# A change to a kernel

A Trainium2 kernel in Tile for eight cores. Each change is traced through the code before it is run; then its result is given, and at the end why.

## The inputs

From the reference program:

~~~python
D_MODEL = 1024
BATCH = 1
SEQ = 512
DEPTH = 2
CTX_LEN = 256
GRID_W = 64
N_BRANCH = 3
BRANCH_W = D_MODEL // 2
RET_HEADS = 4
RET_DK = BRANCH_W // RET_HEADS
DIFF_HEADS = 4
DIFF_DV = BRANCH_W // DIFF_HEADS
DIFF_DQK = DIFF_DV // 2
MLP_GROUPS = 4
MLP_GW = BRANCH_W // MLP_GROUPS
CHUNK = 128
RET_CHUNK = 128
Q_BLOCK = 128
ROPE_BASE = 10000.0
EPS = 1e-6
KV_SIZES = (BRANCH_W, BRANCH_W, BRANCH_W, BRANCH_W)
REST_SIZES = (BRANCH_W,) * 7 + (N_BRANCH * D_MODEL,)
IN_SIZES = KV_SIZES + REST_SIZES
KV_COLS = 4 * BRANCH_W
IN_COLS = KV_COLS + 7 * BRANCH_W + N_BRANCH * D_MODEL
kernel_name = "hybrid_retention_gmlp_diffattn_prefix_dit"
_drawn_inputs = setup_float32
def setup_float32(seed: int = 0) -> dict:
    key = jax.random.key(0)
    ks = jax.random.split(key, 16)
    f32 = jnp.float32
    nrm = jax.random.normal
    x = nrm(ks[0], (BATCH, SEQ, D_MODEL), f32)
    c = nrm(ks[1], (BATCH, D_MODEL), f32)
    ctx = nrm(ks[2], (BATCH, CTX_LEN, D_MODEL), f32)
    c_ctx = nrm(ks[3], (D_MODEL,), f32)
    w_mod = nrm(ks[4], (DEPTH, D_MODEL, 3 * D_MODEL), f32) * (0.5 * D_MODEL ** -0.5)
    b_mod = 0.02 * nrm(ks[5], (DEPTH, 3 * D_MODEL), f32)
    g_pre = 1.0 + 0.05 * nrm(ks[6], (DEPTH, D_MODEL), f32)
    g_post = 1.0 + 0.05 * nrm(ks[7], (DEPTH, D_MODEL), f32)
    w_in = nrm(ks[8], (DEPTH, D_MODEL, IN_COLS), f32) * (D_MODEL ** -0.5)
    base = jnp.log(2.0 ** (5.0 + jnp.arange(RET_HEADS, dtype=f32)) - 1.0)
    ret_decay_logit = base[None, None, :] + 0.1 * nrm(ks[9], (DEPTH, 2, RET_HEADS), f32)
    mlp_w_s = nrm(ks[10], (DEPTH, MLP_GROUPS, CHUNK, CHUNK), f32) * (CHUNK ** -0.5)
    mlp_b_s = 1.0 + 0.1 * nrm(ks[11], (DEPTH, MLP_GROUPS, CHUNK), f32)
    diff_lambda_q = 0.1 * nrm(ks[12], (DEPTH, 2, DIFF_DQK), f32)
    diff_lambda_k = 0.1 * nrm(ks[13], (DEPTH, 2, DIFF_DQK), f32)
    w_branch_out = nrm(ks[14], (DEPTH, N_BRANCH, BRANCH_W, D_MODEL), f32) * (BRANCH_W ** -0.5)
    w_out = nrm(ks[15], (DEPTH, D_MODEL, D_MODEL), f32) * (D_MODEL ** -0.5)
    return {"x": x, "c": c, "ctx": ctx, "c_ctx": c_ctx, "w_mod": w_mod, "b_mod": b_mod,
            "g_pre": g_pre, "g_post": g_post, "w_in": w_in, "ret_decay_logit": ret_decay_logit,
            "mlp_w_s": mlp_w_s, "mlp_b_s": mlp_b_s, "diff_lambda_q": diff_lambda_q,
            "diff_lambda_k": diff_lambda_k, "w_branch_out": w_branch_out, "w_out": w_out}
def setup_float32(seed=0):
    import zlib
    import numpy as np
    out = dict(_drawn_inputs(seed))
    spreads = {}
    factors = {'g_post': 2.762, 'diff_lambda_q': 2.672, 'diff_lambda_k': 8.0}
    for name, (base, spread) in spreads.items():
        noise = np.random.default_rng([zlib.crc32(name.encode()), seed]).standard_normal(out[name].shape)
        drawn = base * np.exp(spread * noise) if base else spread * noise
        out[name] = __import__('jax').numpy.asarray(drawn.astype(out[name].dtype))
    for name, factor in factors.items():
        out[name] = (out[name] * factor).astype(out[name].dtype)
    return out
def setup_inputs():
    return {k: jnp.asarray(v).astype(jnp.bfloat16) for k, v in setup_float32(0).items()}
~~~

## The kernel

This version passes the check below. Parts that the changes do not touch are left out, as marked.

~~~python
import math
import numpy as np
import ml_dtypes
import concourse.bass as bass
from concourse import mybir
from concourse.kernels.custom_comms.operand import get_peer_info
from concourse.libnrt import ArmIdentity
from concourse.replica_groups import logical_to_physical_core_id
BF = mybir.dt.bfloat16
F32 = mybir.dt.float32
ACT = mybir.ActivationFunctionType
OP = mybir.AluOpType
AX = mybir.AxisListType
# ... lines 14 to 33 left out
    rope = np.zeros((2, 128, 4, 384), np.float32)
    rope[:, :, 0, 256:] = 1.0
    rope[:, :, 2, 256:] = 1.0
    sv = np.zeros((2, 128, 8), np.float32)
# ... lines 38 to 43 left out
        sv[s] = np.array([s, 1 - s, 256 + 128 * s, 512 - 128 * s, 128 + 384 * s, 640 - 384 * s, 0, 0])
# ... lines 45 to 49 left out
    diff = (np.arange(256)[None, :] - i[:, None]).astype(np.float32)
    bf = ml_dtypes.bfloat16
    return rope.reshape(2, 128, -1).astype(bf), sv, mats.astype(bf), diff
def kernel(tc, ins, outs):
    nc = tc.nc
    rope_np, sv_np, mats_np, diff_np = _tables()
    rope_d = nc.inline_tensor(rope_np, name="rope_tab")
    sv_d = nc.inline_tensor(sv_np, name="s_tab")
    mats_d = nc.inline_tensor(mats_np, name="mat_tab")
    diff_d = nc.inline_tensor(diff_np, name="diff_tab")
    V, S, G, T = nc.vector, nc.scalar, nc.gpsimd, nc.tensor
# ... lines 61 to 69 left out
    ):
# ... lines 71 to 80 left out
        with tc.manual_schedule(engines={mybir.EngineType.PE, mybir.EngineType.DVE, mybir.EngineType.Activation, mybir.EngineType.Pool, mybir.EngineType.SP}), tc.collective(replica_groups=GROUPS, shared_outs=shared, sems=13) as cc:
            (sem_mod0, sem_mod1, sem_kv0, sem_kv1, sem_st0, sem_st1,
# ... lines 83 to 90 left out
            def group_send(src_of, dst_of, sem):
                for arm, lg, pa in arms():
                    near, far, fmask = [], [], 0
                    for qd in range(4):
                        p = pa(2 * qd + (lg & 1))
                        info = get_peer_info(arm.pa, p)
                        piece = ([src_of(qd)], [bass.Dst(dst_of(lg >> 1), rid=p.rid, pnc=p.pnc, write_sem=sem.sem)])
# ... lines 98 to 120 left out
            def final_fill():
                for arm, lg, pa in arms():
                    if lg:
                        p = pa(lg)
                        for sem in (sem_f0, sem_f1):
                            for _ in range(4):
                                cc.remote_sem_update(sem, pid=p.pnc, routing_id=p.rid, dma_engine_mask=0xFFFF)
            wm = {}
            def load_wm(l):
                wm[l] = wp.tile([128, 8, 384], BF, name="wm", tag="wm")
# ... lines 131 to 171 stand in the diff
                                      reason="few loads in flight")
                chain.append(ins_)
# ... lines 174 to 181 stand in the diff
                wv[l] = wp.tile([128, 8, 2, 128], BF, name="w_v", tag="w_v", bufs=1)
                load_blk(wv[l][:, :, 0, :], l, "rv")
                load_blk(wv[l][:, :, 1, :], l, "dv")
# ... lines 185 to 190 stand in the diff
                for b in ("mu", "mg"):
                    wqk[l][b] = wp.tile([128, 8, 128], BF, name=f"w_{b}", tag=f"w_{b}", bufs=1)
                    load_blk(wqk[l][b][:], l, b)
                for b in range(3):
                    wl[l, b] = wp.tile([128, 8, 256], BF, name=f"w_l{b}", tag=f"w_l{b}", bufs=1)
# ... lines 196 to 198 left out
            def load_out(l):
                wbo[l], wou[l] = [], []
                for b in range(3):
                    t = wp.tile([128, 4, 1024], BF, name=f"w_bo{b}", tag=f"w_bo{b}", bufs=1)
                    for h in range(2):
                        throttled(nc.sync.dma_start(
                            out=t[:, 2 * h:2 * h + 2, :],
                            in_=ins["w_branch_out"][l, b].rearrange("(k p) c -> p k c", p=128)[:, 2 * h:2 * h + 2, :]))
                    wbo[l].append(t)
                t = wp.tile([128, 8, 1024], BF, name="w_out", tag="w_out", bufs=1)
                for h in range(4):
                    throttled(nc.sync.dma_start(
# ... lines 211 to 222 stand in the diff
            V.memset(warm[:], 0.0)
            lns = cp.tile([128, 1], F32, name="lns")
            LNS = math.log(128.0 ** -0.5)
            SCL = 128.0 ** -0.5
# ... lines 227 to 231 left out
            def keep_warm(n):
                pw = pp.tile([128, 256], F32, name="pj", tag="pj")
                for _ in range(n):
                    T.matmul(pw[:], lhsT=warm[:, 0:128], rhs=warm[:], start=True, stop=True)
# ... lines 236 to 239 left out
            labs = cp.tile([128, 4], F32, name="labs")
            V.tensor_tensor(labs[:], lab[:], lgx[:], OP.max)
# ... lines 242 to 254 stand in the diff
            V.tensor_scalar(csb[:], cs[:], 0.5, None, OP.mult)
            psc_ = pp.tile([128, 64], BF, name="pj", tag="pj")
            T.transpose(psc_[:, 0:16], csb[:], ident[0:16, 0:16])
            scT = cp.tile([128, 16], BF, name="scT")
# ... lines 259 to 261 left out
            psg_ = pp.tile([128, 64], BF, name="pj", tag="pj")
            T.transpose(psg_[:, 0:38], grow[0:38, :], ident[0:38, 0:38])
            gT = cp.tile([128, 38], F32, name="gT")
            V.tensor_copy(gT[:], psg_[:, 0:38])
# ... lines 266 to 277 stand in the diff
                mv = modall[l][:].rearrange("p r (j v) -> p (r j) v", v=2)
                g = cp.tile([128, 2, 8], F32, name=f"gsx{l}")
                for v in range(2):
                    V.scalar_tensor_tensor(g[:, v, :], mv[:, 8:16, v], 1.0, gT[:, l * 8:l * 8 + 8], OP.add, OP.mult)
                gsx[l] = g
                return mv
            def post_gain(l, mv):
                gg = cp.tile([128, 2, 8], F32, name=f"ggc{l}")
# ... lines 286 to 311 stand in the diff
                sc = cp.tile([128, 16], F32, name=f"msc{l}")
                def col(i):
                    return sc[:, i:i + 1]
                V.tensor_scalar(col(0), f, sv[:, 0:1], None, OP.mult)
# ... lines 316 to 324 left out
                M = ap.tile([128, 6, 256], BF, name=f"Mx{l}", tag="Mx")
                Mx[l] = M
                S.activation(M[:, 3, :], dif[:], ACT.Exp, scale=col(2), bias=col(5))
                S.activation(M[:, 4, :], dif[:], ACT.Exp, scale=col(2), bias=col(7))
                yield
                for jt in range(2):
                    w1 = tp.tile([128, 256], F32, name="mw", tag="mw")
# ... lines 332 to 348 stand in the diff
            rs0 = cp.tile([128, 4], F32, name="rs0")
            for t in (0, 1, 2):
                jk = ap.tile([128, 1024], F32, name="z", tag="z") if t == 1 else ap.tile([128, 1024], BF, name="junk", tag="xnf")
                if t == 1:
                    V.scalar_tensor_tensor(jk[:], xt[:, t, :], 1.0, xt[:, t, :], OP.mult, OP.mult, accum_out=ss0[:, t:t + 1])
                else:
                    S.activation(jk[:], xt[:, t, :], ACT.Square, accum_out=ss0[:, t:t + 1])
            for t in range(3):
                V.tensor_scalar(rs0[:, t:t + 1], ss0[:, t:t + 1], 1.0 / 1024, EPS, OP.mult, OP.add)
# ... lines 358 to 381 stand in the diff
                dprod = tp.tile([128, 256], F32, name="mw", tag="mw")
                G.tensor_tensor(dprod[:], dlam[:, 0, :], dlam[:, 1, :], OP.mult)
                dsum = cp.tile([128, 4], F32, name="dsum")
                V.tensor_reduce(dsum[:], dprod[:].rearrange("p (a b) -> p a b", b=64), AX.X, OP.add)
                dexp = cp.tile([128, 4], F32, name="dexp")
                S.activation(dexp[:], dsum[:], ACT.Exp)
                for l in range(2):
                    V.scalar_tensor_tensor(lam[:, l:l + 1], dexp[:, 2 * l:2 * l + 1], lam_init[l], dexp[:, 2 * l + 1:2 * l + 2], OP.add, OP.subtract)
                yield
            wsT = cp.tile([128, 2, 128], BF, name="wsT")
            def spatial():
                psw = pp.tile([128, 2, 128], BF, name="pj", tag="pj")
                for l in range(2):
# ... lines 395 to 401 stand in the diff
                    while tasks and len(active) < window:
                        active.append(tasks.pop(0))
                    for g in list(active):
                        try:
# ... lines 406 to 418 stand in the diff
                nt = ntile[l]
                kvo = ap.tile([128, 1536], BF, name=f"kvo{l}", tag="kvo")
                rqT = ap.tile([128, 384], BF, name=f"rqT{l}", tag="rqT")
                dqT = ap.tile([128, 384], BF, name=f"dqT{l}", tag="dqT")
                sg = ap.tile([128, 3, 256], BF, name=f"sg{l}", tag="sg")
                mvb = ap.tile([128, 3, 128], BF, name=f"mvb{l}", tag="mvb")
                st = ap.tile([128, nt, 6], F32, name=f"st{l}")
                osend = ap.tile([128, 4, 3, ntok[l]], BF, name=f"osend{l}", tag="osend")
                gsend = ap.tile([128, 4, 6, ntok[l]], BF, name=f"gsend{l}", tag="gsend")
                def proj(ps_, wk, ctx, k0=0, k1=8):
                    n = 384 if ctx else 256
                    for k in range(k0, k1):
                        T.matmul(ps_[:, 0:n], lhsT=wk(k), rhs=h[:, k, 0:n], start=(k == 0), stop=(k == 7))
# ... lines 432 to 446 stand in the diff
                def values(t):
                    ps_ = pp.tile([128, 256], F32, name="pj", tag="pj")
# ... lines 449 to 471 stand in the diff
                    yield
                def spread(fn, src, dst, br):
                    fn(dst[:, :, br, 0:64], src[:, 0:256].rearrange("p (a b) -> p a b", a=4), 0)
                    if full:
                        fn(dst[:, :, br, 64:96], src[:, 256:384].rearrange("p (a b) -> p a b", a=4), 1)
                ug = ap.tile([128, 384], BF, name=f"ug{l}", tag="ug")
                ub = ap.tile([128, 384], BF, name=f"ub{l}", tag="ub")
# ... lines 479 to 494 stand in the diff
                    j = kt % 3
                    rsrc[kt] = (buf[:, j * 128:(j + 1) * 128], buf[:, 768 + 256 * j:896 + 256 * j],
                                buf[:, 384 + j * 128:512 + j * 128], buf[:, 896 + 256 * j:1024 + 256 * j])
                ret_c1, ret_c2 = 1.0 / (128 * 0.25), EPS / 0.25
                on = ap.tile([128, 2, 3, 128], BF, name=f"on{l}", tag="on")
                rss = ap.tile([128, 12], F32, name=f"rss{l}", tag="rss")
                A = ap.tile([128, 6, 256], BF, name=f"A{l}", tag="A")
                Ac = ap.tile([128, 2, 128], BF, name="Ac") if full else None
                def ret_own():
# ... lines 504 to 532 stand in the diff
                    V.tensor_scalar(rss[:, 3 + t:4 + t], rss[:, t:t + 1], ret_c1, ret_c2, OP.mult, OP.add)
                    rsqrt(rss[:, 6 + t:7 + t], rss[:, 3 + t:4 + t], 1)
                    yield
                    V.scalar_tensor_tensor(on[:, 0, t, :], ps_[:], rss[:, 6 + t:7 + t], sg[:, t, 0:128], OP.mult, OP.mult)
# ... lines 537 to 539 left out
                def diff(t):
                    nk = 384 if t < 2 else 128
# ... lines 542 to 558 stand in the diff
                    V.tensor_tensor(pm[0][:, :, 0:nk], pm[0][:, :, 0:nk], pm[1][:, :, 0:nk], OP.subtract)
                    V.tensor_scalar(c(6), c(2), c(2), dc2, OP.mult, OP.mult)
                    yield
                    pst = pp.tile([128, 6, 128], BF, name="pj", tag="pj")
                    kts = list(range(6)) if t < 2 else [2, 5]
# ... lines 564 to 575 stand in the diff
                    V.tensor_scalar(c(8), c(7), dc1, c(6), OP.mult, OP.add)
                    rsqrt(c(9), c(8), 1)
                    yield
# ... lines 579 to 581 left out
                def mix():
# ... lines 583 to 587 left out
                    for t in range(nt):
                        V.tensor_scalar(vn[:, t, :], mvb[:, t, :], mva[:, t, 0:1], mva[:, t, 3:4], OP.subtract, OP.mult)
                    yield
                    pss = pp.tile([128, 384], F32, name="pj", tag="pj")
                    for t in range(nt):
                        T.matmul(pss[:, t * 128:(t + 1) * 128], lhsT=vn[:, t, :], rhs=wsT[:, l, :], start=True, stop=True)
                    yield
                    spb = tp.tile([128, 384], BF, name="spb", tag="spb", bufs=1)
                    V.tensor_tensor(spb[:, 0:nq].rearrange("p (t i) -> p t i", i=128), pss[:, 0:nq].rearrange("p (t i) -> p t i", i=128),
                                    bs[:, l, :].unsqueeze(1).to_broadcast([128, nt, 128]), OP.add)
                    spread(lambda d, s_, i: V.scalar_tensor_tensor(
                        d, s_, 0.5, ug[:, 256 * i:256 * i + (128 if i else 256)].rearrange("p (a b) -> p a b", a=4), OP.mult, OP.mult),
                        spb, osend, 1)
# ... lines 601 to 614 stand in the diff
                        for t in range(nt):
                            T.transpose(pst[:, t * 128:(t + 1) * 128], on[:, i, t, :], ident)
                        if i:
# ... lines 618 to 637 stand in the diff
                n = ntok[l]
                yT = ap.tile([128, 2, 4, n], BF, name=f"yT{l}", tag="yT")
                P = ap.tile([128, 8, 384], BF, name=f"P{l}", tag="hT")[:].rearrange("p k t -> p (k t)")[:, 0:24 * n].rearrange("p (a b t) -> p a b t", a=4, b=6)
                pst = {}
# ... lines 642 to 645 left out
                                two = pp.tile([128, 2, 512], F32, name="sc", tag="sc", bufs=2)
                            ps_ = two[:, b % 2, 0:4 * n].rearrange("p (c t) -> p c t", c=4)
                        else:
                            ps_ = pp.tile([128, 4, n], F32, name="pj", tag="pj")[:]
# ... lines 650 to 659 left out
                for hf in (0, 1):
                    pv = P[:, 2 * hf:2 * hf + 2].rearrange("p a b t -> p (a b t)")
                    V.tensor_tensor(pv, pv, grecv[l][:, 2 * hf:2 * hf + 2].rearrange("p a b t -> p (a b t)"), OP.mult)
                    pb = P[:, 2 * hf:2 * hf + 2].rearrange("p a (b h) t -> p a b (h t)", h=2)
# ... lines 664 to 679 stand in the diff
                for h in range(2):
# ... lines 681 to 692 stand in the diff
            for h in merge(0, xres, x1):
                if xn1 is None:
                    xn1 = ap.tile([128, 1024], BF, name="xn1", tag="xnf")
                    mv1 = gains(1)
# ... lines 697 to 702 left out
            psh = pp.tile([128, 8, 96], BF, name="pj", tag="pj")
# ... lines 704 to 707 left out
            for v, (a, b) in enumerate(((0, 64), (64, 96))):
                V.tensor_tensor(hm[:, :, a:b], psh[:, :, a:b], gsx[1][:, v, :].unsqueeze(2).to_broadcast([128, 8, b - a]), OP.mult)
# ... lines 710 to 727 stand in the diff
                final_send(h, xf[:, h * 512:(h + 1) * 512], (sem_f0, sem_f1)[h])
# ... lines 729 to 734 left out
~~~

## The check

Each version is built for the chip and then run in the instruction-level simulator with its race detector on. The run must end, and the outputs must be finite and agree with the reference within bounds. A version can fail by a data race, a semaphore race, a deadlock, NaN or inf, wrong values, a read of memory that it has not written, or a refusal by the build. The simulator fills memory that was never written with NaN and refuses most reads of bytes that still belong to an earlier tile. Tile gives a tile its slot at its first write; tiles of one tag take their slots in the order in which the code first writes them, while other ready work may be reordered; a deadlock over slots is found when the kernel is built.

## Change 1, to the kernel above

~~~diff
--- before.py
+++ after.py
@@ -131,41 +131,51 @@
                 for h in range(2):
                     nc.sync.dma_start(out=wm[l][:, 4 * h:4 * h + 4, :],
                                       in_=ins["w_mod"][l].rearrange("(k p) c -> p k c", p=128)[:, 4 * h:4 * h + 4, :])
+            sync = nc.sync.dma_start
+            crow = cp.tile([16, 128], BF, name="crow")
+            sync(out=crow[0:8, :], in_=ins["c"][0].rearrange("(k p) -> k p", p=128))
+            sync(out=crow[8:16, :], in_=ins["c_ctx"].rearrange("(k p) -> k p", p=128))
             load_wm(0)
             rdl = cp.tile([128, 4], BF, name="rdl")
             S.dma_start(out=rdl[:], in_=ins["ret_decay_logit"].rearrange("l t h -> (l t h)").partition_broadcast(128))
-            crow = cp.tile([16, 128], BF, name="crow")
-            S.dma_start(out=crow[0:8, :], in_=ins["c"][0].rearrange("(k p) -> k p", p=128))
-            S.dma_start(out=crow[8:16, :], in_=ins["c_ctx"].rearrange("(k p) -> k p", p=128))
             mats = cp.tile([128, 3, 128], BF, name="mats")
             S.dma_start(out=mats[:], in_=mats_d[:, :, :])
             ident = mats[:, 0, :]
+            grow = cp.tile([64, 128], BF, name="grow")
+            S.dma_start(out=grow[32:38, :], in_=ins["b_mod"].rearrange("l (k p) -> (l k) p", p=128))
+            sync(out=grow[0:16, :], in_=ins["g_pre"].rearrange("l (k p) -> (l k) p", p=128))
+            sync(out=grow[16:32, :], in_=ins["g_post"].rearrange("l (k p) -> (l k) p", p=128))
             xt = ap.tile([128, 3, 1024], BF, name="xt", tag="xt")
-            nc.sync.dma_start(out=xt[:, 0:2, :], in_=ins["x"][0].rearrange("(t p) d -> p t d", p=128))
-            nc.sync.dma_start(out=xt[:, 2, :], in_=ins["ctx"][0])
-            grow = cp.tile([64, 128], BF, name="grow")
-            S.dma_start(out=grow[0:16, :], in_=ins["g_pre"].rearrange("l (k p) -> (l k) p", p=128))
-            S.dma_start(out=grow[16:32, :], in_=ins["g_post"].rearrange("l (k p) -> (l k) p", p=128))
-            S.dma_start(out=grow[32:38, :], in_=ins["b_mod"].rearrange("l (k p) -> (l k) p", p=128))
+            for t in range(2):
+                sync(out=xt[:, t, :], in_=ins["x"][0, 128 * t:128 * t + 128, :])
+            sync(out=xt[:, 2, :], in_=ins["ctx"][0])
+            dif = cp.tile([128, 256], F32, name="dif")
+            sync(out=dif[:], in_=diff_d[:, :])
             sv = cp.tile([128, 8], F32, name="sv")
-            nc.sync.dma_start(out=sv[:], in_=sv_d[bass.ds(s, 1), :, :].rearrange("a p n -> p (a n)"))
-            dif = cp.tile([128, 256], F32, name="dif")
-            S.dma_start(out=dif[:], in_=diff_d[:, :])
+            sync(out=sv[:], in_=sv_d[bass.ds(s, 1), :, :].rearrange("a p n -> p (a n)"))
             rope = cp.tile([128, 4, 384], BF, name="rope")
             dlam = cp.tile([128, 2, 256], BF, name="dlam")
             wsr = cp.tile([128, 2, 128], BF, name="wsr")
             bs = cp.tile([128, 2, 128], BF, name="bs")
             def load_rest():
-                nc.sync.dma_start(out=rope[:], in_=rope_d[bass.ds(s, 1), :, :].rearrange("a p (n t) -> p (a n) t", t=384))
-                S.dma_start(out=dlam[:, 0, :], in_=ins["diff_lambda_q"].rearrange("l t h -> (l t h)").partition_broadcast(128))
-                S.dma_start(out=dlam[:, 1, :], in_=ins["diff_lambda_k"].rearrange("l t h -> (l t h)").partition_broadcast(128))
-                S.dma_start(out=wsr[:], in_=ins["mlp_w_s"].rearrange("l g i j -> i (l g) j"))
-                S.dma_start(out=bs[:], in_=ins["mlp_b_s"].rearrange("l g i -> (l g i)").partition_broadcast(128).rearrange("p (l i) -> p l i", l=2))
+                throttled(sync(out=rope[:], in_=rope_d[bass.ds(s, 1), :, :].rearrange("a p (n t) -> p (a n) t", t=384)))
+            def load_small():
+                sync(out=dlam[:, 0, :], in_=ins["diff_lambda_q"].rearrange("l t h -> (l t h)").partition_broadcast(128))
+                sync(out=dlam[:, 1, :], in_=ins["diff_lambda_k"].rearrange("l t h -> (l t h)").partition_broadcast(128))
+                sync(out=wsr[:], in_=ins["mlp_w_s"].rearrange("l g i j -> i (l g) j"))
+                sync(out=bs[:], in_=ins["mlp_b_s"].rearrange("l g i -> (l g i)").partition_broadcast(128).rearrange("p (l i) -> p l i", l=2))
             BLK = {"rk": 0, "rv": 1, "dk": 2, "dv": 3, "rq": 4, "rg": 5, "dq": 6, "dg": 7, "mu": 8, "mv": 9, "mg": 10}
             wqk = [{} for _ in range(2)]
             wv, wg, wl, wbo, wou = {}, {}, {}, {}, {}
             chain = []
+            def after(ins_, other):
+                tc.add_manual_dep(ins_.ins, other.ins.name,
+                                  mybir.DependencyInfo(mybir.DependencyClass.Sync, mybir.DependencyReason.DATA),
+                                  reason="send first")
+            hold = []
             def throttled(ins_):
+                while hold:
+                    after(ins_, hold.pop())
                 if len(chain) >= 3:
                     tc.add_manual_dep(ins_.ins, chain[-3].ins.name,
                                       mybir.DependencyInfo(mybir.DependencyClass.Sync, mybir.DependencyReason.DATA),
@@ -174,8 +184,10 @@
             def load_blk(dst, l, b):
                 throttled(nc.sync.dma_start(
                     out=dst, in_=ins["w_in"][l].rearrange("(k p) c -> p k c", p=128)[:, :, bass.ds(q * 128 + BLK[b] * 512, 128)]))
-            def load_in(l, then=lambda: None):
+            def load_in(l, then=lambda: None, then2=lambda: None):
                 for b in ("rk", "dk"):
+                    if b == "dk":
+                        yield
                     wqk[l][b] = wp.tile([128, 8, 128], BF, name=f"w_{b}", tag=f"w_{b}", bufs=1)
                     load_blk(wqk[l][b][:], l, b)
                 then()
@@ -185,6 +197,7 @@
                 for b in ("rq", "dq"):
                     wqk[l][b] = wp.tile([128, 8, 128], BF, name=f"w_{b}", tag=f"w_{b}", bufs=1)
                     load_blk(wqk[l][b][:], l, b)
+                then2()
                 wg[l] = wp.tile([128, 8, 3, 128], BF, name="w_g", tag="w_g", bufs=1)
                 for i, b in enumerate(("rg", "dg", "mv")):
                     load_blk(wg[l][:, :, i, :], l, b)
@@ -211,12 +224,9 @@
                         out=t[:, 2 * h:2 * h + 2, :],
                         in_=ins["w_out"][l].rearrange("(k p) c -> p k c", p=128)[:, 2 * h:2 * h + 2, :]))
                 wou[l] = t
-            load_in(0, load_rest)
-            xres = ap.tile([96, 1024], BF, name="xres")
-            nc.sync.dma_start(out=xres[0:64], in_=ins["x"][0, bass.ds(q * 64, 64), :])
-            nc.sync.dma_start(out=xres[64:96], in_=ins["ctx"][0, bass.ds(q * 32, 32), :])
-            load_wm(1)
-            load_out(0)
+            early = load_in(0, load_rest, load_small)
+            next(early)
+            dm = cp.tile([128, 4], F32, name="dm")
             mhalf = cp.tile([128, 4], F32, name="mhalf")
             V.memset(mhalf[:], -0.5)
             warm = cp.tile([128, 256], BF, name="warm")
@@ -242,13 +252,13 @@
             lm = cp.tile([128, 4], F32, name="lm")
             V.tensor_scalar(lm[:], lab[:], 0.0, None, OP.max)
             le = cp.tile([128, 4], F32, name="le")
+            S.activation(dm[:], mhalf[:], ACT.Exp)
             S.activation(le[:], labs[:], ACT.Exp, scale=-1.0)
             ct = cp.tile([16, 128], F32, name="ct")
             S.activation(ct[:], crow[:], ACT.Tanh, scale=0.5)
             ll = cp.tile([128, 4], F32, name="ll")
             S.activation(ll[:], le[:], ACT.Ln, bias=1.0)
-            dexp0 = cp.tile([128, 4], F32, name="dexp0")
-            S.activation(dexp0[:], le[:], ACT.Exp)
+            S.activation(dm[:], le[:], ACT.Exp)
             cs = cp.tile([16, 128], F32, name="cs")
             V.scalar_tensor_tensor(cs[:], ct[:], 1.0, crow[:], OP.add, OP.mult)
             csb = cp.tile([16, 128], BF, name="csb")
@@ -266,12 +276,18 @@
             gsx, ggp = {}, {}
             def modulation(l, sem):
                 ml = cp.tile([128, 6], F32, name=f"modloc{l}")
-                psm = [pp.tile([128, 2], F32, name="pj", tag="pj") for j in range(3)]
-                for k in range(8):
-                    for j in range(3):
-                        T.matmul(psm[j][:], lhsT=wm[l][:, k, j * 128:(j + 1) * 128], rhs=scT[:, k::8], start=(k == 0), stop=(k == 7))
+                if l:
+                    psl = pp.tile([128, 6], F32, name="pj", tag="pj")
+                    psm = [psl[:, 2 * j:2 * j + 2] for j in range(3)]
+                else:
+                    psm = [pp.tile([128, 2], F32, name="pj", tag="pj")[:] for j in range(3)]
+                order = [(k, j) for k in range(8) for j in range(3)] if l == 0 else [(k, j) for j in range(3) for k in range(8)]
+                for k, j in order:
+                        T.matmul(psm[j], lhsT=wm[l][:, k, j * 128:(j + 1) * 128], rhs=scT[:, k::8], start=(k == 0), stop=(k == 7))
                 for j in range(3):
-                    V.tensor_scalar(ml[:, 2 * j:2 * j + 2], psm[j][:], gT[:, 32 + 3 * l + j:33 + 3 * l + j], None, OP.add)
+                    last = V.tensor_scalar(ml[:, 2 * j:2 * j + 2], psm[j], gT[:, 32 + 3 * l + j:33 + 3 * l + j], None, OP.add)
+                if l == 0:
+                    hold.append(last)
                 inc = cc.remote_dma_broadcast_einops(modall[l][:], ml[:], remote_sem=sem, repeat="R p f -> S p R f")
                 cc.wait_inc(sem, inc, acquire=[modall[l][:]])
             def gains(l):
@@ -286,26 +302,36 @@
                 for v in range(2):
                     V.tensor_tensor(gg[:, v, :], mv[:, 16:24, v], gT[:, 16 + l * 8:24 + l * 8], OP.mult)
                 ge = tp.tile([128, 8, 96], BF, name="gexp", tag="gexp", bufs=1)
-                G.tensor_copy(ge[:, :, 0:64], gg[:, 0, :].unsqueeze(2).to_broadcast([128, 8, 64]))
-                G.tensor_copy(ge[:, :, 64:96], gg[:, 1, :].unsqueeze(2).to_broadcast([128, 8, 32]))
+                V.tensor_copy(ge[:, :, 0:64], gg[:, 0, :].unsqueeze(2).to_broadcast([128, 8, 64]))
+                V.tensor_copy(ge[:, :, 64:96], gg[:, 1, :].unsqueeze(2).to_broadcast([128, 8, 32]))
+                yield
                 r = ap.tile([96, 1024], BF, name=f"ggp{l}")
+                ggp[l] = r
                 for h in range(2):
                     psr = pp.tile([96, 512], F32, name="pj", tag="pj")
                     for k4 in range(4):
                         T.matmul(psr[:, k4 * 128:(k4 + 1) * 128], lhsT=ge[:, h * 4 + k4, :], rhs=ident, start=True, stop=True)
+                    yield
                     S.copy(r[:, h * 512:(h + 1) * 512], psr[:])
-                ggp[l] = r
-            keep_warm(4)
+            keep_warm(18)
             modulation(0, sem_mod0)
+            for _ in early:
+                pass
+            xres = ap.tile([96, 1024], BF, name="xres")
+            load_wm(1)
+            load_out(0)
+            sync(out=xres[0:64], in_=ins["x"][0, bass.ds(q * 64, 64), :])
+            sync(out=xres[64:96], in_=ins["ctx"][0, bass.ds(q * 32, 32), :])
             idsc = cp.tile([128, 128], BF, name="idsc")
-            G.tensor_scalar(idsc[:], ident, SCL, None, OP.mult)
             rpos = cp.tile([128, 2, 256], F32, name="rpos")
             rneg = cp.tile([128, 2, 256], F32, name="rneg")
-            for jt in range(2):
-                G.tensor_scalar(rpos[:, jt, :], dif[:], -128.0 * jt, 0.0, OP.add, OP.max)
-                G.tensor_tensor(rneg[:, jt, :], rpos[:, jt, :], dif[:], OP.subtract)
-                if jt:
-                    G.tensor_scalar(rneg[:, jt, :], rneg[:, jt, :], 128.0, None, OP.add)
+            def distances():
+                V.tensor_scalar(idsc[:], ident, SCL, None, OP.mult)
+                for jt in range(2):
+                    V.tensor_scalar(rpos[:, jt, :], dif[:], -128.0 * jt, 0.0, OP.add, OP.max)
+                for jt in range(2):
+                    V.tensor_tensor(rneg[:, jt, :], rpos[:, jt, :], dif[:], OP.subtract)
+                V.tensor_scalar(rneg[:, 1, :], rneg[:, 1, :], 128.0, None, OP.add)
             Mx, Mc = {}, {}
             def masks(l):
                 f, b = lg[:, 2 * l:2 * l + 1], lg[:, 2 * l + 1:2 * l + 2]
@@ -332,17 +358,19 @@
                     V.tensor_scalar(w1[:], rneg[:, jt, :], b, None, OP.mult)
                     V.scalar_tensor_tensor(w1[:], rpos[:, jt, :], f, w1[:], OP.mult, OP.add)
                     S.activation(M[:, jt, :], w1[:], ACT.Exp, bias=lns[:])
-                    G.tensor_tensor(M[:, jt, jt * 128:(jt + 1) * 128], M[:, jt, jt * 128:(jt + 1) * 128], idsc[:], OP.add)
+                    yield
+                    V.tensor_tensor(M[:, jt, jt * 128:(jt + 1) * 128], M[:, jt, jt * 128:(jt + 1) * 128], idsc[:], OP.add)
                     yield
                 for kt, o in ((2, 8), (5, 10)):
                     e2 = tp.tile([128, 256], BF, name="mw2", tag="mw2")
                     S.activation(M[:, kt, :], dif[:], ACT.Exp, scale=f, bias=col(o))
                     S.activation(e2[:], dif[:], ACT.Exp, scale=col(4), bias=col(o + 1))
-                    G.tensor_tensor(M[:, kt, :], M[:, kt, :], e2[:], OP.add)
+                    yield
+                    V.tensor_tensor(M[:, kt, :], M[:, kt, :], e2[:], OP.add)
                     yield
                 if l == 0:
                     mc = ap.tile([128, 2, 128], BF, name="Mc")
-                    G.tensor_copy(mc[:, 0, :], M[:, 0, 0:128])
+                    V.tensor_copy(mc[:, 0, :], M[:, 0, 0:128])
                     S.activation(mc[:, 1, :], dif[:, 0:128], ACT.Exp, scale=col(2), bias=col(6))
                     Mc[0] = mc
             ss0 = cp.tile([128, 4], F32, name="ss0")
@@ -358,24 +386,22 @@
                 rsqrt(rs0[:, t:t + 1], rs0[:, t:t + 1], 1)
             for t in range(3):
                 V.tensor_scalar(xt[:, t, :], xt[:, t, :], rs0[:, t:t + 1], None, OP.mult)
+            distances()
             mk0 = masks(0)
             next(mk0)
             keep_warm(16)
             hT = ap.tile([128, 8, 384], BF, name="hT", tag="hT")
-            psx = []
-            for k2 in range(4):
-                pst = pp.tile([128, 2, 384], BF, name="pj", tag="pj")
-                for i in range(2):
-                    for t in range(3):
-                        T.transpose(pst[:, i, t * 128:(t + 1) * 128], xt[:, t, (2 * k2 + i) * 128:(2 * k2 + i + 1) * 128], ident)
-                psx.append(pst)
-            pw = pp.tile([128, 2, 512], F32, name="sc", tag="sc", bufs=2)
-            for _ in range(12):
-                T.matmul(pw[:, 0, 0:256], lhsT=warm[:, 0:128], rhs=warm[:], start=True, stop=True)
+            psx = [pp.tile([128, 4, 256], BF, name="pj", tag="pj") for _ in range(2)]
+            psc_ = pp.tile([128, 8, 128], BF, name="pj", tag="pj")
+            for k in range(8):
+                for t in range(3):
+                    T.transpose(psx[k // 4][:, k % 4, t * 128:(t + 1) * 128] if t < 2 else psc_[:, k, :],
+                                xt[:, t, k * 128:(k + 1) * 128], ident)
+            keep_warm(6)
             mv0 = gains(0)
             for k in range(8):
-                V.tensor_scalar(hT[:, k, 0:256], psx[k // 2][:, k % 2, 0:256], gsx[0][:, 0, k:k + 1], mv0[:, k, 0:1], OP.mult, OP.add)
-                S.activation(hT[:, k, 256:384], psx[k // 2][:, k % 2, 256:384], ACT.Identity, scale=gsx[0][:, 1, k:k + 1], bias=mv0[:, k, 1:2])
+                V.tensor_scalar(hT[:, k, 0:256], psx[k // 4][:, k % 4, :], gsx[0][:, 0, k:k + 1], mv0[:, k, 0:1], OP.mult, OP.add)
+                S.activation(hT[:, k, 256:384], psc_[:, k, :], ACT.Identity, scale=gsx[0][:, 1, k:k + 1], bias=mv0[:, k, 1:2])
             lam_init = [0.8 - 0.6 * math.exp(-0.3 * l) for l in range(2)]
             lam = cp.tile([128, 2], F32, name="lam")
             def lambdas():
@@ -395,7 +421,7 @@
                     T.transpose(psw[:, l, :], wsr[:, l, :], ident)
                 yield
                 V.tensor_copy(wsT[:], psw[:])
-            def run(tasks, window=2, fill=None):
+            def pipe(tasks, window=2, fill=None):
                 tasks = list(tasks)
                 active = []
                 while tasks or active:
@@ -406,13 +432,12 @@
                             next(g)
                         except StopIteration:
                             active.remove(g)
-                    if fill:
-                        for f in fill:
-                            try:
-                                next(f)
-                                break
-                            except StopIteration:
-                                pass
+                    if fill is not None:
+                        next(fill, None)
+                    yield
+            def run(tasks, window=2, fill=None):
+                for _ in pipe(tasks, window, fill):
+                    pass
             def layer(l, h, side):
                 full = l == 0
                 nq = 384 if full else 256
@@ -432,15 +457,17 @@
                 def roped(blk, dst, n, which, scale):
                     ps_ = pp.tile([128, 384], F32, name="pj", tag="pj")
                     proj(ps_, lambda k: wqk[l][blk][:, k, :], n == 384)
+                    yield
                     zc = tp.tile([128, 256], BF, name="zc", tag="zc")
                     S.activation(zc[:], ps_[:, 0:256], ACT.Copy, scale=scale)
                     t1 = tp.tile([128, 256], BF, name="t1", tag="t1")
-                    G.tensor_tensor(t1[:], zc[:], rope[:, 2 * which, 0:256], OP.mult)
+                    V.tensor_tensor(t1[:], zc[:], rope[:, 2 * which, 0:256], OP.mult)
                     if n == 384:
                         S.activation(dst[:, 256:384], ps_[:, 256:384], ACT.Copy, scale=scale)
                     yield
                     p2 = pp.tile([128, 256], F32, name="pj", tag="pj")
                     T.matmul(p2[:], lhsT=mats[:, 1 + which, :], rhs=zc[:], start=True, stop=True)
+                    yield
                     t2 = tp.tile([128, 256], BF, name="t2", tag="t2")
                     V.tensor_tensor(t2[:], p2[:], rope[:, 2 * which + 1, 0:256], OP.mult)
                     V.tensor_tensor(dst[:, 0:256], t1[:], t2[:], OP.add)
@@ -449,23 +476,23 @@
                     for k in range(8):
                         T.matmul(ps_[:], lhsT=h[:, k, t * 128:(t + 1) * 128], rhs=wv[l][:, k, :, :].rearrange("p a b -> p (a b)"),
                                  start=(k == 0), stop=(k == 7))
-                    V.tensor_copy(kvo[:, 768 + 256 * t:1024 + 256 * t], ps_[:])
-                    yield
+                    yield
+                    S.copy(kvo[:, 768 + 256 * t:1024 + 256 * t], ps_[:])
                 def send_kv():
                     pair_send(kvo[:], peer[l][:], (sem_kv0, sem_kv1)[l])
                     cc.wait_inc((sem_kv0, sem_kv1)[l], 16, acquire=[peer[l][:]])
-                    yield
                 def gate(t):
                     ps_ = pp.tile([128, 384], F32, name="pj", tag="pj")
                     for k in range(8):
                         T.matmul(ps_[:], lhsT=h[:, k, t * 128:(t + 1) * 128], rhs=wg[l][:, k, :, :].rearrange("p a b -> p (a b)"),
                                  start=(k == 0), stop=(k == 7))
+                    yield
                     th = tp.tile([128, 256], F32, name="th", tag="th", bufs=1)
                     S.activation(th[:], ps_[:, 0:256], ACT.Tanh, scale=0.5)
+                    S.copy(mvb[:, t, :], ps_[:, 256:384])
+                    yield
                     V.bn_stats(st[:, t, :], ps_[:, 256:384])
-                    S.copy(mvb[:, t, :], ps_[:, 256:384])
                     V.scalar_tensor_tensor(sg[:, t, :], th[:], 1.0, ps_[:, 0:256], OP.add, OP.mult)
-                    yield
                 def send_stats():
                     group_send(lambda qd: st[:], lambda qs: strecv[l][:, qs], (sem_st0, sem_st1)[l])
                     cc.wait_inc((sem_st0, sem_st1)[l], 32, acquire=[strecv[l][:]])
@@ -479,16 +506,17 @@
                 def mlp_u():
                     psu = pp.tile([128, 384], F32, name="pj", tag="pj")
                     proj(psu, lambda k: wqk[l]["mu"][:, k, :], full)
+                    yield
                     S.copy(ub[:, 0:nq], psu[:, 0:nq])
-                    yield
                 def mlp_g():
                     psg = pp.tile([128, 384], F32, name="pj", tag="pj")
                     proj(psg, lambda k: wqk[l]["mg"][:, k, :], full)
+                    yield
                     th = tp.tile([128, 384], F32, name="th4", tag="th4")
                     S.activation(th[:, 0:nq], psg[:, 0:nq], ACT.Tanh, scale=0.5)
+                    yield
                     V.scalar_tensor_tensor(ug[:, 0:nq], th[:, 0:nq], 1.0, psg[:, 0:nq], OP.add, OP.mult)
                     G.tensor_tensor(ug[:, 0:nq], ug[:, 0:nq], ub[:, 0:nq], OP.mult)
-                    yield
                 rsrc = {}
                 for kt in range(6):
                     buf = kvo if kt < 3 else peer[l]
@@ -504,29 +532,31 @@
                     for kt in (0, 1, 2):
                         ps_ = pp.tile([128, 256], F32, name="pj", tag="pj")
                         T.matmul(ps_[:], lhsT=rsrc[kt][0], rhs=rqT[:, 0:256], start=True, stop=True)
+                        yield
                         V.tensor_tensor(A[:, kt, :], ps_[:], Mx[l][:, kt, :], OP.mult)
-                        yield
                 def ret_peer():
                     ps_ = pp.tile([128, 2, 256], F32, name="pj", tag="pj")
                     for i, kt in enumerate((3, 4)):
                         T.matmul(ps_[:, i, :], lhsT=rsrc[kt][0], rhs=rqT[:, 0:256], start=True, stop=True)
+                    yield
                     V.tensor_tensor(A[:, 3:5, :], ps_[:], Mx[l][:, 3:5, :], OP.mult)
-                    yield
                     ps_ = pp.tile([128, 256], F32, name="pj", tag="pj")
                     T.matmul(ps_[:], lhsT=rsrc[5][0], rhs=rqT[:, 0:256], start=True, stop=True)
+                    yield
                     V.tensor_tensor(A[:, 5, :], ps_[:], Mx[l][:, 5, :], OP.mult)
                     if full:
                         ps_ = pp.tile([128, 2, 128], F32, name="pj", tag="pj")
                         for i, kt in enumerate((2, 5)):
                             T.matmul(ps_[:, i, :], lhsT=rsrc[kt][0], rhs=rqT[:, 256:384], start=True, stop=True)
+                        yield
                         V.tensor_tensor(Ac[:], ps_[:], Mc[0][:], OP.mult)
-                    yield
                 def ret_out(t):
                     ps_ = pp.tile([128, 128], F32, name="pj", tag="pj")
                     kts = range(6) if t < 2 else (2, 5)
                     for n, kt in enumerate(kts):
                         lh = A[:, kt, t * 128:(t + 1) * 128] if t < 2 else Ac[:, n, :]
                         T.matmul(ps_[:], lhsT=lh, rhs=rsrc[kt][1], start=(n == 0), stop=(n == len(kts) - 1))
+                    yield
                     jk = tp.tile([128, 128], BF, name="jk", tag="jk")
                     S.activation(jk[:], ps_[:], ACT.Square, accum_out=rss[:, t:t + 1])
                     yield
@@ -542,17 +572,20 @@
                     ko = 384 - nk
                     def c(i):
                         return dss[:, t, i:i + 1]
-                    pm = []
+                    pm, pcs = [], []
                     for m in range(2):
                         psc = pp.tile([128, 2, 512], F32, name="sc", tag="sc", bufs=2)
                         for hb, buf in enumerate((kvo, peer[l])):
                             T.matmul(psc[:, hb, 0:nk], lhsT=dqT[64 * m:64 * m + 64, t * 128:(t + 1) * 128],
                                      rhs=buf[64 * m:64 * m + 64, 384 + ko:768], start=True, stop=True)
-                        V.tensor_reduce(c(m), psc[:, :, 0:nk], AX.XY, OP.max, negate=True)
+                        pcs.append(psc)
+                    yield
+                    for m in range(2):
+                        V.tensor_reduce(c(m), pcs[m][:, :, 0:nk], AX.XY, OP.max, negate=True)
                         p = tp.tile([128, 2, 384], BF, name=f"p{m}", tag=f"p{m}")
-                        S.activation(p[:, :, 0:nk], psc[:, :, 0:nk], ACT.Exp, bias=c(m), accum_out=c(2 + m))
+                        S.activation(p[:, :, 0:nk], pcs[m][:, :, 0:nk], ACT.Exp, bias=c(m), accum_out=c(2 + m))
                         pm.append(p)
-                        yield
+                    yield
                     V.reciprocal(c(4), c(3))
                     V.tensor_scalar(c(5), c(2), lam[:, l:l + 1], c(4), OP.mult, OP.mult)
                     V.tensor_scalar(pm[1][:, :, 0:nk], pm[1][:, :, 0:nk], c(5), None, OP.mult)
@@ -564,12 +597,14 @@
                     for n, kt in enumerate(kts):
                         off = (kt % 3) * 128 if t < 2 else 0
                         T.transpose(pst[:, n, :], pm[0][:, kt // 3, off:off + 128], ident)
+                    yield
                     aT = tp.tile([128, 6, 128], BF, name="aT", tag="aT")
                     S.copy(aT[:, 0:len(kts), :], pst[:, 0:len(kts), :])
                     yield
                     ps_ = pp.tile([128, 128], F32, name="pj", tag="pj")
                     for n, kt in enumerate(kts):
                         T.matmul(ps_[:], lhsT=aT[:, n, :], rhs=rsrc[kt][3], start=(n == 0), stop=(n == len(kts) - 1))
+                    yield
                     jk = tp.tile([128, 128], BF, name="jk", tag="jk")
                     S.activation(jk[:], ps_[:], ACT.Square, accum_out=c(7))
                     yield
@@ -601,14 +636,14 @@
                 def mlog(i):
                     ps_ = pp.tile([128, 384], F32, name="pj", tag="pj")
                     b, hh = i // 2, i % 2
-                    for k0 in (0, 4):
-                        proj(ps_, lambda k: wl[l, b][:, k, hh * 128:(hh + 1) * 128], full, k0, k0 + 4)
-                        if k0:
-                            th = tp.tile([128, 384], F32, name="th4", tag="th4")
-                            S.activation(th[:, 0:nq], ps_[:, 0:nq], ACT.Tanh, scale=0.5)
-                            eng = V if i == 5 else G
-                            spread(lambda d, s_, _: eng.tensor_scalar(d, s_, 1.0, None, OP.add), th, gsend, i)
-                        yield
+                    proj(ps_, lambda k: wl[l, b][:, k, hh * 128:(hh + 1) * 128], full, 0, 4)
+                    yield
+                    proj(ps_, lambda k: wl[l, b][:, k, hh * 128:(hh + 1) * 128], full, 4, 8)
+                    yield
+                    th = tp.tile([128, 384], F32, name="th4", tag="th4")
+                    S.activation(th[:, 0:nq], ps_[:, 0:nq], ACT.Tanh, scale=0.5)
+                    yield
+                    spread(lambda d, s_, _: V.tensor_scalar(d, s_, 1.0, None, OP.add), th, gsend, i)
                 def outs_t():
                     for br, i in ((0, 0), (2, 1)):
                         pst = pp.tile([128, 384], BF, name="pj", tag="pj")
@@ -618,20 +653,23 @@
                             spread(lambda d, s_, _: S.copy(d, s_), pst, osend, br)
                         else:
                             spread(lambda d, s_, _: V.tensor_copy(d, s_), pst, osend, br)
-                        yield
                     group_send(lambda qd: osend[:, qd], lambda qs: orecv[l][:, qs], (sem_o0, sem_o1)[l])
                     cc.wait_inc((sem_o0, sem_o1)[l], 32, acquire=[orecv[l][:]])
                 run([roped("rk", kvo[:, 0:384], 384, 0, 1.0), roped("dk", kvo[:, 384:768], 384, 1, 1.0),
-                     values(0), values(1), values(2)], fill=side[0])
-                run([send_kv()])
-                run([roped("rq", rqT, nq, 0, 1.0), roped("dq", dqT, nq, 1, 0.125)]
-                    + [gate(t) for t in range(nt)] + [send_stats()], fill=side[1])
-                run([mlp_u(), ret_own(), mlp_g()])
+                     values(0), values(1), values(2)], 3, fill=side[0])
+                send_kv()
+                for _ in side[0]:
+                    pass
+                run([roped("rq", rqT, nq, 0, 1.0), roped("dq", dqT, nq, 1, 0.125), gate(0), ret_own(), gate(1)], 3, fill=side[1])
                 ml = [mlog(i) for i in range(6)]
-                dts = [diff(0), ret_peer(), diff(1), ret_out(0), mix()] + ([diff(2)] if full else []) + [ret_out(t) for t in range(1, nt)]
-                run(dts, 3, fill=ml[0:3])
-                run([outs_t()])
-                run(ml)
+                bts = ([gate(2)] if full else []) + [send_stats()] + side[2] + [mlp_u(), mlp_g()] + ml[:3]
+                fill = pipe(bts, 2)
+                dts = [diff(0), ret_peer(), ret_out(0), diff(1), mix()] + ([diff(2)] if full else []) + [ret_out(t) for t in range(1, nt)]
+                run(dts, 2, fill=fill)
+                tail = pipe([fill] + ml[3:], 2)
+                next(tail)
+                outs_t()
+                run([tail])
                 group_send(lambda qd: gsend[:, qd], lambda qs: grecv[l][:, qs], (sem_g0, sem_g1)[l])
                 cc.wait_inc((sem_g0, sem_g1)[l], 32, acquire=[grecv[l][:]])
             def merge(l, res, dst):
@@ -664,16 +702,16 @@
                     V.tensor_tensor(pb[:, :, 0, :], pb[:, :, 0, :], pb[:, :, 1, :], OP.add)
                     V.tensor_tensor(yT[:, hf].rearrange("p (a b) t -> p a (b t)", a=2), pb[:, :, 0, :], pb[:, :, 2, :], OP.add)
                 keep_warm(8)
-                pso = pp.tile([128, 2, 512], F32, name="sc", tag="sc", bufs=2)
                 sm = ap.tile([128, 8], F32, name=f"sm{l}")
                 z = ap.tile([128, 1024], F32, name="z", tag="z")
                 jk = ap.tile([128, 1024], BF, name="junk", tag="xnf")
                 for h in range(2):
+                    pso = pp.tile([128, 512], F32, name="pj", tag="pj")
                     for k in range(8):
-                        T.matmul(pso[0:n, h, :], lhsT=yT[:, k // 4, k % 4, :], rhs=wou[l][:, k, h * 512:(h + 1) * 512],
+                        T.matmul(pso[0:n, :], lhsT=yT[:, k // 4, k % 4, :], rhs=wou[l][:, k, h * 512:(h + 1) * 512],
                                  start=(k == 0), stop=(k == 7))
-                    S.activation(jk[0:n, h * 512:(h + 1) * 512], pso[0:n, h, :], ACT.Square, accum_out=sm[0:n, h:h + 1])
-                    V.tensor_tensor(z[0:n, h * 512:(h + 1) * 512], pso[0:n, h, :], ggp[l][0:n, h * 512:(h + 1) * 512], OP.mult)
+                    S.activation(jk[0:n, h * 512:(h + 1) * 512], pso[0:n, :], ACT.Square, accum_out=sm[0:n, h:h + 1])
+                    V.tensor_tensor(z[0:n, h * 512:(h + 1) * 512], pso[0:n, :], ggp[l][0:n, h * 512:(h + 1) * 512], OP.mult)
                 V.tensor_tensor(sm[0:n, 2:3], sm[0:n, 0:1], sm[0:n, 1:2], OP.add)
                 V.tensor_scalar(sm[0:n, 3:4], sm[0:n, 2:3], 1.0 / 1024, 4 * EPS, OP.mult, OP.add)
                 rsqrt(sm[0:n, 4:5], sm[0:n, 3:4], 1)
@@ -681,12 +719,12 @@
                     cols = slice(h * 512, (h + 1) * 512)
                     V.scalar_tensor_tensor(dst[0:n, cols], z[0:n, cols], sm[0:n, 4:5], res[0:n, cols], OP.mult, OP.add)
                     yield h
-            for _ in mk0:
+            def mod1():
+                modulation(1, sem_mod1)
+                yield
+            layer(0, hT, (pipe([mk0], 1), pipe([spatial(), lambdas()], 1), [mod1(), post_gain(0, mv0)]))
+            for _ in load_in(1):
                 pass
-            layer(0, hT, ([lambdas()], [spatial()]))
-            modulation(1, sem_mod1)
-            post_gain(0, mv0)
-            load_in(1)
             x1 = ap.tile([96, 1024], F32, name="x1")
             sn = ap.tile([128, 8], F32, name="sn")
             xn1 = None
@@ -710,18 +748,19 @@
                 V.tensor_tensor(hs[:, :, a:b], hm[:, :, a:b], mv1[:, 0:8, v].unsqueeze(2).to_broadcast([128, 8, b - a]), OP.add)
             group_send(lambda qd: hs[:], lambda qs: hall[:, qs], sem_h)
             cc.wait_inc(sem_h, 32, acquire=[hall[:]])
-            final_fill()
-            for _ in masks(1):
-                pass
-            post_gain(1, mv1)
-            keep_warm(20)
+            mk1 = masks(1)
+            next(mk1)
+            keep_warm(24)
+            def fills():
+                final_fill()
+                yield
             hT1 = ap.tile([128, 8, 384], BF, name="hT1", tag="xt")
             for k2 in range(4):
                 V.tensor_copy(hT1[:, 2 * k2:2 * k2 + 2, 0:256].rearrange("p k (q t) -> p k q t", t=64),
                               hall[:, :, 2 * k2:2 * k2 + 2, 0:64].rearrange("p q k t -> p k q t"))
                 S.copy(hT1[:, 2 * k2:2 * k2 + 2, 256:384].rearrange("p k (q t) -> p k q t", t=32),
                        hall[:, :, 2 * k2:2 * k2 + 2, 64:96].rearrange("p q k t -> p k q t"))
-            layer(1, hT1, ([], []))
+            layer(1, hT1, (pipe([mk1], 1), None, [fills(), post_gain(1, mv1)]))
             load_out(1)
             xf = ap.tile([64, 1024], BF, name="xf", tag="xf")
             for h in merge(1, x1, xf):
~~~

### Trace

Step 1. Hunks in order, without judgement.
- Loads: `crow`, parts of `grow`, `xt`, `dif` and the small tables move to `sync`. New `load_small`, `after` and `hold`. `throttled` adds a dependency on whatever is in `hold`.
- `load_in` becomes a generator with one `yield` before "dk", plus `then2`. `early` is started with one `next`.
- `dm` replaces `dexp0`, and one extra Exp is added.
- `modulation`: for l=1 one PSUM tile `psl` [128,6] holds three groups, j outermost.
- `post_gain` becomes a generator. Gpsimd elementwise work moves to VectorE. `distances()` is deferred.
- `masks`: more yields.
- `hT` build: two `psx` banks and one `psc_` bank, tag "pj".
- `run` is rebuilt on the generator `pipe`.
- Layer tasks: yields move from after the PSUM readers to before them. `gate(2)`, `send_stats`, `side[2]`, `mlp_u`, `mlp_g` and `ml[:3]` become the background `bts`.
- `merge`: `pso` becomes one "pj" bank per half.
- `mod1`, `fills` and `post_gain` are handed to `layer` as `side[2]`.

Step 2. Can the held DMA deadlock the SP queue? `hold.append(last)` makes the next throttled load (the "dk" block) wait for the last `tensor_scalar` of `modulation(0)`. That instruction needs `wm[0]`, `scT` (from `crow` and `mats`) and `gT` (from `grow`). All of those loads are traced before `next(early)`, on SP or ACT. None stands behind the held load. `while hold: after(ins_, hold.pop())` empties the list, so the dependency is taken once. No cycle.

Step 3. Does `early` leave a weight unloaded? `next(early)` traces "rk" and stops at `if b == "dk": yield`. After `modulation(0)`, `for _ in early: pass` runs dk, `load_rest`, rv/dv, rq/dq, `load_small` and the rest. The first `roped` comes later, so `rope`, `dlam`, `wsr` and `bs` all have writers before their readers. `for _ in load_in(1)` runs the second generator to its end.

Step 4. Do three groups in `psl` destroy each other? With l=1 the order is j=0, k=0..7, then j=1, then j=2. The flag at j=1, k=0 clears has_written over the bank, but the j=0 sum is already complete. The Trainium skill's PSUM page says only bits are cleared and the data stays. Sequential groups are sound; the k-outer order is kept only for l=0, where each group has its own tile.

Step 5. Banks of the `hT` build. The old code held four "pj" tiles at once, so four slots exist. The new one holds `psx[0]`, `psc_` (first written at k=0, t=2) and `psx[1]` (at k=4). `keep_warm(6)` takes the fourth. Each tile is 4·256·2 = 2048 or 8·128·2 = 2048 bytes, one bank. VectorE reads `psx` and ScalarE reads `psc_`, in different banks. No conflict there.

Step 6. Are `distances` and `masks` complete before use? `distances()` is traced ahead of `next(mk0)` and writes `idsc`, `rpos` and `rneg`. `for _ in side[0]: pass` drains `mk0` before `ret_own` reads `Mx`. For l=1 the same line drains `mk1`. Satisfied.

Step 7. Are `wsT` and `lam` written before `mix` and `diff`? Run 2 has rq, dq (four nexts each), gate(0) (three), `ret_own` (four) and gate(1) (three), window 3. Rounds 1-3 hold rq, dq and gate(0). Round 4 adds `ret_own`, round 5 adds gate(1), and round 7 ends. That gives seven fill steps. `pipe([spatial(), lambdas()], 1)` needs two for `spatial`, and the third writes `lam`. Both are traced in time.

Step 8. Does `mix` find `ug`? In layer 0, `dts` with window 2 gives `ret_peer` rounds 1-4, `ret_out(0)` rounds 5-8, `diff(0)` rounds 1-9, and `mix` from round 10. The background: gate(2) rounds 1-3, `send_stats` 1-2, `mod1` 3-4, `post_gain` 4-7, `mlp_u` 5-6, `mlp_g` 7-9. The `ug` write is traced in round 9, one round before `mix` starts. It holds by a narrow margin, though this same schedule puts gate(2) and `send_stats` side by side, which needs its own look.

Step 9. Is `st[:, 2, :]` written when `send_stats` sends it? In layer 0, `nt` is 3 and `st = ap.tile([128, nt, 6], F32, name=f"st{l}")`. Run 2 executes only `gate(0)` and `gate(1)`, so columns t=0 and t=1 are written. `bts` begins `[gate(2)] + [send_stats()]`, and `fill = pipe(bts, 2)`.

Round 1 by hand: `while tasks and len(active) < window` appends gate(2) and then `send_stats`. `for g in list(active)` steps gate(2) first: eight matmuls into `ps_`, then the new `yield`. Next comes `send_stats`: it has no yield ahead of `group_send(lambda qd: st[:], ...)`, so the whole of `st` is taken as the DMA source now.
Round 2: gate(2) does the Tanh and `S.copy(mvb...)`, then yields again.
Round 3: only now `V.bn_stats(st[:, t, :], ps_[:, 256:384])` with t=2.

The send is thus traced two rounds before the sole writer of `st[:, 2, :]`.

Step 10. Can dependency tracking repair that? Dependencies follow traced accesses. The earlier read and later write give a write-after-read edge: `bn_stats` of t=2 waits for the send, never the reverse. The tile's name is its own tag, so no earlier layer put data there. 128 × 6 fp32 values go out never written. In the old code `[gate(t) for t in range(nt)] + [send_stats()]` ran with window 2 but `gate` did all its work, `bn_stats` included, before its only yield. The moved yield together with the window breaks it.

Step 11. Consequence if the read itself were let through: the unwritten bytes are NaN. They land in `strecv[0]` on the group's cores. `mix` uses `mva[:, t, ...]` for t up to `nt`-1 = 2, whose derivation lies in lines left out. NaN would follow there, after the faulty read.

Step 12. Remaining places. In layer 1, `nt` is 2 and gate(0), gate(1) finish in run 2, so `send_stats` is good there. `ggp[l]` is filled when `run([tail])` exhausts `fill`, before `merge` reads it. `outs_t()` is now a plain function, called after `run(dts)`. `final_fill` still precedes `final_send`. `pso` uses one bank per half and both readers take the same half.

Step 13. Weighing. The loads, banks, masks and `ug` order all close on printed lines. The send of `st` in layer 0 does not; it is certain on every schedule and on every core. The forecast is a read of never-written memory at the `send_stats` transfer, with NaN as its later sign if the read were not stopped.

Verdict before the run: it reads memory that it has not written, or goes out of bounds (chance of passing: 4 in 100).

### Result

The version read memory that it had not written, or went out of bounds.

~~~text
concourse.bass_interp.WorkerFailure: Worker process crashed during simulation: 1 (exit code 1), 2 (exit code 1), 3 (exit code 1), 4 (exit code 1), 5 (exit code 1), 6 (exit code 1), 7 (exit code 1), 8 (exit code 1)
Worker 1 raised RuntimeError: Attempt to read data for sbuf tensor st0_416 (id: 84) accessed memory that's partially uninitialized
(The other workers' errors are in this exception's `raised`, and on stderr.)
~~~

## Trying a fix

Step 9 found this fault: the message's `st0_416` is `st` of layer 0, partially uninitialized in column t=2 because `send_stats` is traced before `gate(2)`'s `bn_stats`. The worker numbers 1 to 8 show that every core fails. Only the printed `bts` line pairs them.

~~~diff
--- before.py
+++ after.py
@@ -663,5 +663,5 @@
                 run([roped("rq", rqT, nq, 0, 1.0), roped("dq", dqT, nq, 1, 0.125), gate(0), ret_own(), gate(1)], 3, fill=side[1])
                 ml = [mlog(i) for i in range(6)]
-                bts = ([gate(2)] if full else []) + [send_stats()] + side[2] + [mlp_u(), mlp_g()] + ml[:3]
+                bts = ([pipe([gate(2), send_stats()], 1)] if full else [send_stats()]) + side[2] + [mlp_u(), mlp_g()] + ml[:3]
                 fill = pipe(bts, 2)
                 dts = [diff(0), ret_peer(), ret_out(0), diff(1), mix()] + ([diff(2)] if full else []) + [ret_out(t) for t in range(1, nt)]
~~~

Window 1 ends `gate(2)` in round 3 and traces the send in round 4, so it waits for all three columns. `mod1` moves to rounds 1-2 and `post_gain` to 3-6; `mlp_u` and `mlp_g` start in round 7, and `ug` is still complete in round 9, before `mix` in round 10. At most four tasks hold a "pj" tile. Layer 1 is unchanged. A later race or wrong value hidden by the early stop is the main risk. Chance of passing: 84 in 100.

The patched version passed the check.

The run confirms that `st` is whole when sent and that the moved tasks pass; it shows nothing of a chip, where the patched version was not run. The patch cures the fault at its source. It gives up the interleaving of `gate(2)` with `send_stats` in layer 0, which share one background slot. Tracing `bn_stats` before the first `yield` of `gate` would be another place. That `mix` starts in round 10 rests partly on left-out lines.

## Why change 1 failed

Tile takes its dependencies from accesses in traced order: a write traced after the send waits for it, and nothing makes the send wait for that write. In the original kernel the gates and `send_stats()` also shared a window of 2, but `gate` issued `bn_stats` before its only `yield`. A chip would be harmed too (not run): by the code, stale bytes go to the group as the t=2 statistics.

The trace in hindsight. The forecast was right, and steps 9 and 10 decided it; recounted, their order holds. Step 1 is wrong that `xt` moves to `sync`: its loads already stood on `nc.sync`, as did those of `sv` and `rope`. It is also too wide on Gpsimd, which keeps the products for `ug` and `dprod`.

Step 8's rounds recount on the printed lines (`mlp_g` 7-9, `mix` from 10); a `yield` in the left-out ends of `ret_out` or `diff` could only start `mix` later. The `ug` read comes after at least two further yields, so the margin is wider than step 8 says. Step 12's time for `ggp[l]` is only the latest one: by step 8's count `post_gain` ends in round 7, inside `run(dts)`.

Step 10's tag claim rests on an unprinted default, but layer 0 is the first writer, so nothing turns on it. Step 11's NaN in `mix` relies on left-out lines and was not run. The message settles that part of `st` was read unwritten; that the part is column 2 follows from the code. The patched version keeps the banks, masks, held loads and `psl` examined in steps 2 to 6, and it passes the check with them.

To carry over. When yields move inside generator tasks that a windowed scheduler interleaves, or the task lists change, step by hand, round by round, all tasks that can be active together, and check that every write a send's source needs is traced before the send itself.
